# A change to a kernel

A Trainium2 kernel in raw Bass. Each change is traced through the code before it is run; then its result is given, and at the end why.

## The inputs

From the reference program:

~~~python
D_MODEL = 1024
BATCH = 1
SEQ = 1024
DEPTH = 2
DEC_BATCH = 8
DEC_SEQ = 8
PAST_LEN = 2048
PAGE_SIZE = 128
HEAD_DIM = 64
MIX_WIDTH = D_MODEL
EPS = 1e-6
A_WIDTH = MIX_WIDTH // 4
A_BLOCKS = A_WIDTH // HEAD_DIM
A_BLOCK = A_WIDTH // A_BLOCKS
CONV_W = 4
RG_C = 8.0
B_HEADS = (MIX_WIDTH // 2) // HEAD_DIM
B_KV_HEADS = B_HEADS // 2
B_GROUP = B_HEADS // B_KV_HEADS
B_WIDTH = B_HEADS * HEAD_DIM
ROPE_DIM = HEAD_DIM // 4
ROPE_THETA = 500000.0
IDX_HEADS = 4
IDX_DIM = 64
TOPK_MAX = 256
Q_BLOCK = 128
C_WIDTH = MIX_WIDTH - A_WIDTH - B_WIDTH
C_HEADS = 4
C_DV = C_WIDTH // C_HEADS
C_DK = C_DV // 2
GATE_RANK = 16
GATE_TAU = 16.0
CHUNK = 64
D_FF = 4 * D_MODEL
IN_SPLITS = (A_WIDTH, A_WIDTH,
             B_HEADS * HEAD_DIM, B_KV_HEADS * HEAD_DIM, B_KV_HEADS * HEAD_DIM,
             IDX_HEADS * IDX_DIM, IDX_DIM, IDX_HEADS,
             C_HEADS * C_DK, C_HEADS * C_DK, C_WIDTH, C_WIDTH, GATE_RANK)
N_IN = sum(IN_SPLITS)
~~~

The reference program's inputs, by name, type and shape:

~~~text
x_prompt: float32 [1, 1024, 1024]
x_sample: float32 [8, 8, 1024]
cache_k: float32 [2, 160, 128, 4, 64]
cache_v: float32 [2, 160, 128, 4, 64]
cache_ki: float32 [2, 160, 128, 64]
state_conv: float32 [2, 8, 3, 256]
state_rglru: float32 [2, 8, 256]
state_gla: float32 [2, 8, 4, 32, 64]
page_table: int32 [8, 16]
norm_mix: float32 [2, 1024]
w_in: float32 [2, 1024, 2644]
conv_w: float32 [2, 4, 256]
conv_b: float32 [2, 256]
rg_wa: float32 [2, 4, 64, 64]
rg_ba: float32 [2, 256]
rg_wx: float32 [2, 4, 64, 64]
rg_bx: float32 [2, 256]
rg_lambda: float32 [2, 256]
q_norm: float32 [2, 64]
k_norm: float32 [2, 64]
gla_wa2: float32 [2, 16, 128]
gla_ba: float32 [2, 128]
gla_norm: float32 [2, 64]
w_out: float32 [2, 1024, 1024]
norm_mlp: float32 [2, 1024]
w_up: float32 [2, 1024, 4096]
w_down: float32 [2, 4096, 1024]
~~~

## The kernel

This version passes the check below. Parts that the changes do not touch are left out, as marked.

~~~python
from contextlib import ExitStack
import numpy as np
import concourse.bass as bass
from concourse import mybir
F32, U32, I32 = mybir.dt.float32, mybir.dt.uint32, mybir.dt.int32
ALU, ACT = mybir.AluOpType, mybir.ActivationFunctionType
AXX = mybir.AxisListType.X
P = 128
DM, DEPTH, NIN, DFF = 1024, 2, 2644, 4096
NT = 8
SEQ = NT * P
SB, ST = 8, 8
SR = SB * ST
TOK = SEQ + SR
NPAGE, TOPK = 16, 256
SW = NPAGE * P + SR
NEG, LOW = -1e30, -3e38
EPS = 1e-6
C_AG, C_CQ, C_Q, C_K, C_QI, C_CV, C_CA = 0, 1860, 512, 1024, 1536, 2116, 2628
TILES = NT + 1
FB = 8
TGROUPS = [(0, 512), (512, 512), (1024, 64)]
PROJ = ("x0", "x1", "C0", "C1", "G0", "G1", "G2", "G3")
def rows(t):
    return P if t < NT else SR
def width(t):
    return (t + 1) * P
def chunks(w):
    return [(c, min(512, w - c)) for c in range(0, w, 512)]
def plan():
    act, dve = [], []
    for l in range(DEPTH):
# ... lines 33 to 67 left out
        for bp in range(4):
            dve += [(l, "s", f"mk{bp}.{c}") for c in range(5)]
            act += [(l, "s", f"PT{bp}.{k}") for k in range(5)]
            act.append((l, "s", f"ot{bp}"))
        for t in range(TILES):
            dve += [(l, t, "r0"), (l, t, "r1")]
            act += [(l, t, "m0"), (l, t, "m1")]
        for f in range(FB):
            act += [(l, f, f"up{i}.{g}") for i in range(4) for g in range(3)]
            dve += [(l, f, f"dn{t}.{n}") for t in range(TILES) for n in range(2)]
    return {k: n for n, k in enumerate(act)}, {k: n for n, k in enumerate(dve)}
def consts():
    parts = {}
    q, s = np.arange(P)[:, None], np.arange(P)[None, :]
    parts["ident"] = (q == s) * 1.0
    parts["keep01"] = (q <= s) * 1.0
    parts["bias"] = np.where(s <= q, 0.0, NEG)
    b, u = q[:SR] // ST, s[:, :SR] // ST
    parts["keep01s"] = ((b == u) & (q[:SR] <= s[:, :SR])) * 1.0
    parts["biass"] = np.where((b == u) & (s[:, :SR] <= q[:SR]), 0.0, NEG)
    parts["bcol"] = np.tile(np.repeat(np.eye(SB), ST, axis=1).reshape(1, SB * SR), (P, 1))
    parts["brow"] = np.repeat(np.eye(SB), ST, axis=0)
    parts["cont"] = np.tile((np.arange(SR) % ST != 0) * 1.0, (P, 1))
    r = np.arange(P)
    selm = np.zeros((SR, 4, P))
    for bp in range(4):
        selm[(2 * bp + r // 64) * ST + r % ST, bp, r] = 1
    parts["selm"] = selm.reshape(SR, 4 * P)
    selh = np.zeros((SR, 2, 4, P))
    for g in range(2):
        selh[(4 * g + r // 32) * ST + r % ST, g, (r % 32) // ST, r] = 1
    parts["selh"] = selh.reshape(SR, 8 * P)
    pos = np.concatenate([np.arange(SEQ), NPAGE * P + np.tile(np.arange(ST), SB)]).astype(np.float32)
    inv = np.float32(500000.0) ** (-(np.arange(8, dtype=np.float32) * np.float32(2) / np.float32(16)))
    ang = pos[:, None] * inv[None, :].astype(np.float32)
    cs = np.zeros((TILES * P, 16))
    cs[:TOK, :8], cs[:TOK, 8:] = np.cos(ang), np.sin(ang)
    parts["rope"] = cs.reshape(TILES, P, 16).transpose(1, 0, 2).reshape(P, TILES * 16)
    at, cols = {}, 0
    for n in sorted(parts, key=lambda n: n in ("selm", "selh")):
        at[n] = (cols, parts[n].shape[1])
        cols += parts[n].shape[1]
    out = np.zeros((P, cols), np.float32)
    for n, a in parts.items():
        out[:a.shape[0], at[n][0]:at[n][0] + a.shape[1]] = a
    return at, out
def program(nc, D, O, const_at, all_cols):
    const_cols = const_at["selm"][0]
    A_AT, D_AT = plan()
    NW = 8 + 4 + 4 + 4 + 2 + 8
    def TT3(l, phase3, t):
        return (2 * l + phase3) * TILES + t
# ... lines 120 to 127 left out
                i += 4 * len(chunks(width(s))) if 2 <= s < NT else 0
            if 1 <= s <= NT:
                n += 1
                Y_ST[l, s - 1] = n
    ctx = ExitStack()
    with ctx, nc.allow_non_contiguous_dma(reason="short vectors and states, element by element"):
        ARENA = 53215 - 128 - const_cols - 8
        arena = ctx.enter_context(nc.sbuf_tensor("arena", [P, ARENA], F32))
        cst = ctx.enter_context(nc.sbuf_tensor("cst", [P, const_cols], F32))
        top = [0]
        def area(*dims):
            n = int(np.prod(dims))
            a = arena[:, top[0]:top[0] + n]
            top[0] += n
            assert top[0] <= ARENA, top[0]
            return view(a, dims)
        def view(a, dims):
            if len(dims) == 2:
                return a.rearrange("p (a b) -> p a b", a=dims[0])
            if len(dims) == 3:
                return a.rearrange("p (a b c) -> p a b c", a=dims[0], b=dims[1])
            if len(dims) == 4:
                return a.rearrange("p (a b c d) -> p a b c d", a=dims[0], b=dims[1], c=dims[2])
            return a
        def cs(name):
            c, w = const_at[name]
            return cst[:, c:c + w]
        ident = cs("ident")
        small = area(256)
        topk_st = area(16).bitcast(U32)
        half = area(16)
        bits = small[:, 0:8].bitcast(U32)
        KTn = area(2, SR)
        Vn = area(256)
        QIs = area(8, 4, 8)
        kiTn = area(SR)
        wca = area(2, 20)
        QT = area(2, 4, P)
        yT = area(2, 8, P)
# ... lines 167 to 177 left out
        KT = area(2, SEQ)
        kiT = area(SEQ)
        V = area(NT, 256)
# ... lines 181 to 203 left out
        EE = area(2, P)
# ... lines 205 to 208 left out
        AT = area(4, P)
        osb = area(256)
        osq = sq.rearrange("p a b -> p (a b)")[:, 512:768]
        S = area(64)
        SBD = area(4, 64)
# ... lines 214 to 219 left out
        PT = area(1, 8, P)
# ... lines 221 to 224 left out
        top[0] = start12
# ... lines 226 to 233 left out
        scoreS = area(SW)
        eqS = area(SW)
        osS = area(P)
        dwi = area(4, SR)
        WiSel = area(2, SR)
        sel = area(12 * P)
        top[0] = 512
        xall = area(TILES, DM)
        xmT = area(8, TOK)
        wup = area(2, 8, 512)
        wdn = area(2, 4, DM)
        hid = area(2, 4, TOK)
        wout = view(arena[:, top[0] - 2 * 4 * TOK:top[0] - 2 * 4 * TOK + 8 * DM], (8, DM))
        gml = area(DM)
        xm = area(DM)
        yTl = area(2, 8, P)
        ptab = ctx.enter_context(nc.sbuf_tensor("ptab", [1, SB * NPAGE], I32))
        bank = [ctx.enter_context(nc.psum_tensor(f"bank{i}", [P, 512], F32)) for i in range(8)]
        x_scr = nc.dram_tensor("x_scratch", (TOK, DM), F32).ap()
        y_scr = nc.dram_tensor("y_scratch", (TILES, P, 8 * P), F32).ap()
        def sem(name):
            return ctx.enter_context(nc.semaphore(name))
        s_cst, s_w, s_x, s_st = sem("consts_in"), sem("weights_in"), [sem("x_in0"), sem("x_in1")], sem("sample_state_in")
        s_met = sem("phase_met")
        s_full_a, s_evac = sem("act_bank_full"), sem("act_bank_evacuated")
        s_full_d, s_took = sem("dve_bank_full"), sem("dve_bank_taken")
# ... lines 260 to 269 left out
        s_wi, s_wis, s_msk, s_nbs, s_ps, s_pvs, s_os = (sem("diag_wi"), sem("wisel_ready"), sem("sample_mask"), sem("smax_ready"),
                                                        sem("sprobs_ready"), sem("spv_done"), sem("so_ready"))
        s_pt, s_sel = sem("page_table_in"), sem("selectors_in")
        s_kiraw = [sem(f"ki_pages_in{i}") for i in range(4)]
        s_Kraw = [sem(f"k_pages_in{i}") for i in range(4)]
        s_V = [sem(f"v_pages_in{i}") for i in range(4)]
        s_wo, s_wup, s_wdn = sem("wout_in"), [sem("wup_in0"), sem("wup_in1")], [sem("wdn_in0"), sem("wdn_in1")]
        s_y = [sem("y_in0"), sem("y_in1")]
        s_hid, s_upd = sem("hidden_squared"), sem("up_block_done")
        s_stx = sem("x_stored")
        s_sp, s_vec, s_kds = sem("softplus_ready"), sem("gate_vectors_ready"), sem("decayed_keys_ready")
        s_hwi = sem("half_score_summed")
        block = ctx.enter_context(nc.Block())
        met = {}
        def meet(eng, name):
            met[name] = met.get(name, 0) + 1
            eng.drain().then_inc(s_met, 1)
            eng.wait_ge(s_met, 5 * met[name])
        def T(l, t):
            return l * TILES + t
        def x_src(l, t):
            if l == 0:
                return D["x_prompt"].rearrange("a (t p) d -> (a t) p d", p=P)[t] if t < NT else D["x_sample"].rearrange("a b d -> (a b) d")
            return x_scr[t * P:t * P + rows(t), :]
        @block.sync
        def _(sp):
            sp.dma_start(cst[:, :], D["consts"][:, 0:const_cols]).then_inc(s_cst, 16)
            sp.dma_start(ptab[:, :], D["page_table"].rearrange("a b -> (a b)").unsqueeze(0)).then_inc(s_pt, 16)
            for l in range(DEPTH):
                def vec(dst, src):
                    sp.dma_start(dst, src).then_inc(s_w, 16)
                for c in range(8):
                    vec(w_in[:, c, :], D["w_in"][l, c * P:(c + 1) * P, :])
                vec(gmix, D["norm_mix"][l].partition_broadcast(P))
                vec(normw[:, 0, :], D["q_norm"][l].partition_broadcast(P))
                vec(normw[:, 1, :], D["k_norm"][l].partition_broadcast(P))
# ... lines 306 to 311 left out
                vec(wa2[0:16, :], D["gla_wa2"][l])
                sp.wait_ge(s_setup, l + 1)
                for w, n in enumerate(("rg_wa", "rg_wx")):
                    for k in range(4):
                        vec(bd[64 * (k % 2):64 * (k % 2) + 64, w, k // 2, 64 * (k % 2):64 * (k % 2) + 64], D[n][l, k])
                for h in range(2):
                    for b in range(SB):
                        sp.dma_start(axs[:, h, b, 0:3], D["state_conv"][l, b, :, h * P:(h + 1) * P].rearrange("j p -> p j")).then_inc(s_st, 16)
                    sp.dma_start(h0s[:, h, :], D["state_rglru"][l, :, h * P:(h + 1) * P].rearrange("b p -> p b")).then_inc(s_st, 16)
                sp.dma_start(Ss[:, :, :], D["state_gla"][l].rearrange("b h d v -> (h d) b v")).then_inc(s_st, 16)
                for t in range(TILES):
                    if t >= 2:
                        sp.wait_ge(s_full_a, A_AT[l, t - 2, "x1"] + 1)
                    sp.dma_start(xb[:rows(t), t % 2, :], x_src(l, t)).then_inc(s_x[t % 2], 16)
                meet(sp, "sp")
                sp.dma_start(sel, D["consts"][:, const_cols:all_cols]).then_inc(s_sel, 16)
                if l == 0:
                    sp.wait_ge(s_pt, 16)
                def page(b, n):
                    return sp.value_load(ptab[0:1, b * NPAGE + n:b * NPAGE + n + 1], min_val=0, max_val=D["cache_k"].shape[1] - 1)
                for n in range(4 * SB):
                    c, b = n // SB, n % SB
                    if n >= 4:
                        sp.wait_ge(s_full_a, A_AT[l, "s", f"kt{(n - 4) // 4}.{n % 4}"] + 1)
                    for k in range(4):
                        sp.dma_start(kiraw[:, n % 4, k, :], D["cache_ki"][l, bass.ds(page(b, 4 * c + k), 1), :, :].rearrange("a p d -> (a p) d")
                                     ).then_inc(s_kiraw[n % 4], 16)
                def load_k(bp):
                    for n in range(8 * bp, 8 * bp + 8):
                        c, j = n % 8 // 2, n % 2
                        if n >= 4:
                            o = n - 4
                            sp.wait_ge(s_full_a, A_AT[l, "s", f"Kt{o // 8 * 5 + o % 8 // 2}.{2 * (o % 2) + 1}"] + 1)
                        for k in range(4):
                            sp.dma_start(Kraw[:, n % 4, k, :], D["cache_k"][l, bass.ds(page(2 * bp + j, 4 * c + k), 1)].rearrange("a p h d -> (a p) (h d)")
                                         ).then_inc(s_Kraw[n % 4], 16)
                for bp in range(4):
                    load_k(bp)
                meet(sp, "sp")
                for c in range(8):
                    sp.dma_start(wout[:, c, :], D["w_out"][l, c * P:(c + 1) * P, :]).then_inc(s_wo, 16)
                sp.dma_start(gml, D["norm_mlp"][l].partition_broadcast(P)).then_inc(s_wo, 16)
                def load_block(f):
                    for c in range(8):
                        sp.dma_start(wup[:, f % 2, c, :], D["w_up"][l, c * P:(c + 1) * P, f * 512:(f + 1) * 512]).then_inc(s_wup[f % 2], 16)
                    for c in range(4):
                        sp.dma_start(wdn[:, f % 2, c, :], D["w_down"][l, f * 512 + c * P:f * 512 + (c + 1) * P, :]).then_inc(s_wdn[f % 2], 16)
                for t in range(TILES):
                    R = rows(t)
                    if t >= 2:
                        sp.wait_ge(s_full_d, D_AT[l, t - 2, "r1"] + 1)
                    sp.dma_start(yTl[:, t % 2, :, 0:R], y_scr[t].rearrange("p (c r) -> p c r", c=8)[:, :, 0:R]).then_inc(s_y[t % 2], 16)
                    sp.dma_start(xall[:R, t, :], x_src(l, t)).then_inc(s_y[t % 2], 16)
                    if t == 2:
                        load_block(0)
                        load_block(1)
                for f in range(2, FB):
                    sp.wait_ge(s_full_d, D_AT[l, f - 2, "dn8.1"] + 1)
                    load_block(f)
                meet(sp, "sp")
        @block.gpsimd
        def _(pool):
            pool.memset(half, -0.5)
            n_out = [0]
            def store(dst, src):
                pool.dma_start(dst, src).then_inc(s_out, 16)
                n_out[0] += 16
            def inv_root(dst, src, scale):
                pool.tensor_scalar(dst, src, scale, EPS, ALU.mult, ALU.add)
                pool.drain()
                return pool.tensor_tensor(dst, dst, half[:dst.shape[0], 0:dst.shape[1]], ALU.pow)
            pool.drain()
            for l in range(DEPTH):
                def rstd(t):
                    pool.wait_ge(s_ssq, TT3(l, 0, t) + 1)
                    inv_root(small[:rows(t), 16:17], small[:rows(t), 15:16], 1.0 / DM).then_inc(s_rstd, 1)
                rstd(0)
                for s in range(TILES + 1):
                    if s < TILES:
# ... lines 391 to 393 left out
                        pool.wait_ge(s_hb, T(l, t) + 1)
                        pool.wait_ge(s_evac, A_AT[l, t, "G1"] + 1)
                        k, ki = hb[:R, 8:12, :], hb[:R, 16, :]
                        if t < NT:
# ... lines 398 to 423 left out
                    if 1 <= s <= NT:
                        t = s - 1
                        pool.wait_ge(s_evac, A_AT[l, t, "yb"] + 1)
                        store(y_scr[t].rearrange("p (c r) -> p c r", c=8), yT[:, t % 2, :, :])
                        pool.wait_ge(s_out, n_out[0])
                        pool.sem_inc(s_stx, 1)
                meet(pool, "pool")
                if l == 0:
                    pool.wait_ge(s_pt, 16)
                def load_v(bp):
                    if bp >= 2:
                        pool.wait_ge(s_pvs, l * 4 + bp - 1)
                    for j in range(2):
                        q = 2 * (bp % 2) + j
                        for k in range(NPAGE):
                            pool.dma_start(Vb[:, q, k, :], D["cache_v"][l, bass.ds(pool.value_load(ptab[0:1, (2 * bp + j) * NPAGE + k:(2 * bp + j) * NPAGE + k + 1], min_val=0, max_val=D["cache_v"].shape[1] - 1), 1)].rearrange("a p h d -> (a p) (h d)")
                                         ).then_inc(s_V[q], 16)
                for bp in range(4):
                    load_v(bp)
                pool.wait_ge(s_evac, A_AT[l, "s", "ot3"] + 1)
                store(y_scr[NT].rearrange("p (c r) -> p c r", c=8)[:, :, 0:SR], yTs[:, :, :])
                pool.wait_ge(s_out, n_out[0])
                meet(pool, "pool")
                for t in range(TILES):
                    R = rows(t)
                    pool.wait_ge(s_ssq, TT3(l, 1, t) + 1)
                    inv_root(small[:R, 16:17], small[:R, 15:16], 1.0 / DM).then_inc(s_rstd, 1)
                for f in range(FB):
                    for i in range(4):
                        for g, (c0, w) in enumerate(TGROUPS):
                            pool.wait_ge(s_evac, A_AT[l, f, f"up{i}.{g}"] + 1)
                            ins = pool.tensor_tensor(hid[:, f % 2, i, c0:c0 + w], hid[:, f % 2, i, c0:c0 + w], hid[:, f % 2, i, c0:c0 + w], ALU.mult)
                    ins.then_inc(s_hid, 1)
                pool.wait_ge(s_took, D_AT[l, FB - 1, "dn8.1"] + 1)
                for t in range(TILES):
                    R = rows(t)
                    if l + 1 < DEPTH:
                        dst = x_scr[t * P:t * P + R, :]
                    else:
# ... lines 463 to 467 left out
        def _(act):
            def take(key):
                n = A_AT[key]
                act.wait_ge(s_full_a, n + 1)
                return bank[n % 4]
            def copy(dst, src, scale=1.0):
                return act.activation(dst, src, ACT.Copy, scale=scale)
            for l in range(DEPTH):
# ... lines 476 to 483 left out
                def square(t):
                    R = rows(t)
                    act.wait_ge(s_x[t % 2], 16 * (l * ((TILES + 1 - t % 2) // 2) + t // 2 + 1))
                    if t:
                        act.wait_ge(s_xn, TT3(l, 0, t))
                    act.activation(xnT[:R].rearrange("p a b -> p (a b)"), xb[:R, t % 2, :], ACT.Square, accum_out=small[:R, 15:16]).then_inc(s_ssq, 1)
                def project(t, i):
                    R = rows(t)
# ... lines 492 to 625 left out
                        def exp(h):
                            act.wait_ge(s_nb, (l * NT + t) * 8 + h + 1)
                            x = lg[:, h % 2, 0:width(t)]
                            act.activation(x, x, ACT.Exp, bias=small[:, 64 + h % 2:65 + h % 2], scale=0.125,
                                           accum_out=small[:, 80 + h:81 + h]).then_inc(s_p, 1)
# ... lines 631 to 646 left out
                for n in range(-1, 10):
# ... lines 648 to 651 left out
                    if n >= 0:
# ... lines 653 to 655 left out
                        elif n >= 2:
                            act.wait_ge(s_full_d, D_AT[l, "s", f"sc{n // 2 - 1}"] + 1)
                        b = take((l, "s", f"in{n}"))
                        act.activation(rls[:, n % 2, 0:w], b[:, 0:w], ACT.Relu, scale=0.125).then_inc(s_evac, 1)
                for m in range(-1, 20):
                    if m + 1 < 20 and (m + 1) % 5 < 4:
# ... lines 662 to 669 left out
                def sexp(bp):
                    act.wait_ge(s_nbs, l * 4 + bp + 1)
                    act.activation(lgS[:, bp, :], lgS[:, bp, :], ACT.Exp, bias=small[:, 116 + bp:117 + bp], scale=0.125,
                                   accum_out=small[:, 120 + bp:121 + bp]).then_inc(s_ps, 1)
# ... lines 674 to 693 left out
                meet(act, "act")
                for t in range(TILES):
                    R = rows(t)
                    act.wait_ge(s_took, D_AT[l, t, "r1"] + 1)
                    act.wait_ge(s_xn, TT3(l, 1, t))
                    if t:
                        act.wait_ge(s_full_a, A_AT[l, t - 1, "m1"] + 1)
                    act.activation(xm[:R], xall[:R, t, :], ACT.Square, accum_out=small[:R, 15:16]).then_inc(s_ssq, 1)
                    for i in range(2):
                        b = take((l, t, f"m{i}"))
                        copy(xmT[:, 4 * i:4 * i + 4, t * P:t * P + R], b[:, 0:4 * R].rearrange("p (c r) -> p c r", c=4)).then_inc(s_evac, 1)
                for f in range(FB):
                    if f >= 2:
                        act.wait_ge(s_full_d, D_AT[l, f - 2, "dn8.1"] + 1)
                    for i in range(4):
                        for g, (c0, w) in enumerate(TGROUPS):
                            b = take((l, f, f"up{i}.{g}"))
                            act.activation(hid[:, f % 2, i, c0:c0 + w], b[:, 0:w], ACT.Relu).then_inc(s_evac, 1)
                meet(act, "act")
        @block.tensor
        def _(pe):
            def a_bank(key):
                n = A_AT[key]
                if n >= 4:
                    pe.wait_ge(s_evac, n - 3)
                return bank[n % 4]
            def d_bank(key):
                n = D_AT[key]
                if n >= 3:
                    pe.wait_ge(s_took, n - 2)
                return bank[4 + n % 3]
            def evac(key):
                pe.wait_ge(s_evac, A_AT[key] + 1)
            mm, tr = pe.matmul, pe.transpose
            pe.wait_ge(s_cst, 16)
            for l in range(DEPTH):
                def project(t, i):
                    R = rows(t)
                    if i < 2:
# ... lines 733 to 735 left out
                        for c in range(4):
                            ins = tr(b[:, c * R:(c + 1) * R], xb[:R, t % 2, (4 * i + c) * P:(4 * i + c + 1) * P], ident[:R, :R])
                        ins.then_inc(s_full_a, 1)
                        return
                    if i == 2:
# ... lines 741 to 749 left out
                    else:
                        for o, c0, w in ([(0, C_Q, 512)], [(0, C_K, 512)], [(0, C_QI, 324), (324, C_CA, 16)], [(0, C_CV, 512)])[i - 4]:
                            for c in range(8):
                                ins = mm(b[:R, o:o + w], xnT[:, c, 0:R], w_in[:, c, c0:c0 + w], start=c == 0, stop=c == 7)
                    ins.then_inc(s_full_a, 1)
                for i in range(8):
                    project(0, i)
                for s in range(TILES + 1):
                    if s < TILES:
                        t, R = s, rows(s)
                        I = ident[:R, :R]
# ... lines 761 to 826 left out
                        def logits(h):
                            p, j, g = h // 4, h // 2 % 2, h % 2
                            for c, (c0, w) in enumerate(chunks(width(t))):
                                b = d_bank((l, t, f"qk{h}.{c}"))
                                mm(b[:, 0:w], QT[64 * j:64 * j + 64, t % 2, 2 * p + g, :], KT[64 * j:64 * j + 64, p, c0:c0 + w],
                                   start=True, stop=True).then_inc(s_full_d, 1)
# ... lines 833 to 868 left out
                def score(n):
                    c, g = n // 2, n % 2
                    w = 512 if c < 4 else SR
                    evac((l, "s", f"in{n}"))
                    if g == 0:
                        scb[0] = d_bank((l, "s", f"sc{c}"))
                    mm(scb[0][:SR, 0:w], WiSel[:, g, :], rls[:, g, 0:w], start=g == 0, stop=g == 1).then_inc(s_full_d if g else s_hwi, 1)
# ... lines 876 to 920 left out
                def spread_mask(bp):
                    for c in range(5):
                        w = 512 if c < 4 else SR
                        b = d_bank((l, "s", f"mk{bp}.{c}"))
                        mm(b[:, 0:w], selm[:SR, bp, :], scoreS[:SR, 512 * c:512 * c + w], start=True, stop=True).then_inc(s_full_d, 1)
                spread_mask(0)
                for bp in range(4):
# ... lines 928 to 930 left out
                    for k in range(5):
# ... lines 932 to 935 left out
                        else:
                            ins = tr(b[:SR, 0:P], lgS[:, bp, NPAGE * P:SW], ident)
                        ins.then_inc(s_full_a, 1)
                    evac((l, "s", f"PT{bp}.4"))
                    if bp == 0:
# ... lines 941 to 943 left out
                    for j in range(2):
                        pe.wait_ge(s_V[2 * (bp % 2) + j], 16 * NPAGE * (l * 2 + bp // 2 + 1))
                        for p in range(2):
                            r = 32 * (2 * j + p)
# ... lines 948 to 954 left out
                    b = a_bank((l, "s", f"ot{bp}"))
                    tr(b[:, 0:P], osS, ident).then_inc(s_full_a, 1)
                meet(pe, "pe")
                pe.wait_ge(s_wo, 16 * 9 * (l + 1))
                def norm_t(t):
                    R = rows(t)
                    pe.wait_ge(s_xn, TT3(l, 1, t) + 1)
                    for i in range(2):
                        b = a_bank((l, t, f"m{i}"))
                        for c in range(4):
                            ins = tr(b[:, c * R:(c + 1) * R], xm[:R, (4 * i + c) * P:(4 * i + c + 1) * P], ident[:R, :R])
                        ins.then_inc(s_full_a, 1)
                for t in range(TILES + 1):
                    if t < TILES:
                        R = rows(t)
                        pe.wait_ge(s_y[t % 2], 32 * (l * ((TILES + 1 - t % 2) // 2) + t // 2 + 1))
                        for n in range(2):
                            b = d_bank((l, t, f"r{n}"))
                            for c in range(8):
                                ins = mm(b[:R, :], yTl[:, t % 2, c, 0:R], wout[:, c, 512 * n:512 * n + 512], start=c == 0, stop=c == 7)
                            ins.then_inc(s_full_d, 1)
                    if t >= 1:
                        norm_t(t - 1)
                evac((l, TILES - 1, "m1"))
                def up(f):
                    pe.wait_ge(s_wup[f % 2], 16 * 8 * (l * 4 + f // 2 + 1))
                    for i in range(4):
                        for g, (c0, w) in enumerate(TGROUPS):
                            b = a_bank((l, f, f"up{i}.{g}"))
                            for c in range(8):
                                ins = mm(b[:, 0:w], wup[:, f % 2, c, i * P:(i + 1) * P], xmT[:, c, c0:c0 + w], start=c == 0, stop=c == 7)
                            ins.then_inc(s_full_a, 1)
                def down(f):
                    pe.wait_ge(s_wdn[f % 2], 16 * 4 * (l * 4 + f // 2 + 1))
                    pe.wait_ge(s_hid, l * FB + f + 1)
                    for t in range(TILES):
                        R = rows(t)
                        for n in range(2):
                            b = d_bank((l, f, f"dn{t}.{n}"))
                            for i in range(4):
                                ins = mm(b[:R, :], hid[:, f % 2, i, t * P:t * P + R], wdn[:, f % 2, i, 512 * n:512 * n + 512], start=i == 0, stop=i == 3)
                            ins.then_inc(s_full_d, 1)
                for f in range(FB + 1):
                    if f < FB:
                        up(f)
                    if f >= 1:
                        down(f - 1)
                meet(pe, "pe")
        @block.vector
        def _(v):
            D_ = v.drain
            tt, ts, stt, cp = v.tensor_tensor, v.tensor_scalar, v.scalar_tensor_tensor, v.tensor_copy
            def take(key):
                n = D_AT[key]
                v.wait_ge(s_full_d, n + 1)
                return bank[4 + n % 3]
            cf, ge = topk_st[:, 0:1], topk_st[:, 1:2]
            cnt, need = small[:, 10:11], small[:, 11:12]
            FIRST = bits[:, 0:1]
            def top_sign(sc, R, junk):
                ts(junk, sc, 0.0, None, ALU.is_ge, ALU.add, accum_out=cnt[:R])
                D_()
                ts(ge[:R], cnt[:R], TOPK - 0.5, None, ALU.is_ge)
                v.memset(cf[:R], 0xBFFFFFFF)
                D_()
                v.copy_predicated(cf[:R], ge[:R], FIRST[:R])
                D_()
            def top_bits(sc, R, junk, high, low):
                for k in range(high, low - 1, -1):
                    ts(junk, sc, cf[:R].bitcast(F32), None, ALU.is_ge, ALU.add, accum_out=cnt[:R])
                    D_()
                    ts(ge[:R], cnt[:R], TOPK - 0.5, float(1 << k), ALU.is_lt, ALU.mult)
                    D_()
                    stt(cf[:R], ge[:R], (1 << k) >> 1, cf[:R], ALU.bitwise_xor, ALU.bitwise_xor)
                    D_()
# ... lines 1030 to 1044 left out
            for l in range(DEPTH):
# ... lines 1046 to 1062 left out
                def norm_x(t):
                    R = rows(t)
                    v.wait_ge(s_rstd, TT3(l, 0, t) + 1)
                    v.wait_ge(s_x[t % 2], 16 * (l * ((TILES + 1 - t % 2) // 2) + t // 2 + 1))
                    stt(xb[:R, t % 2, :], xb[:R, t % 2, :], small[:R, 16:17], gmix[:R], ALU.mult, ALU.mult).then_inc(s_xn, 1)
# ... lines 1068 to 1105 left out
                            def xs(j):
                                return ax[:, h, j:j + P] if t < NT else axs[:, h, :, j:j + ST]
# ... lines 1108 to 1281 left out
                for c in range(5):
                    b = take((l, "s", f"sc{c}"))
                    if c < 4:
                        cp(scoreS[:SR, 512 * c:512 * c + 512], b[:SR, :]).then_inc(s_took, 1)
                    else:
                        tt(scoreS[:SR, 2048:SW], b[:SR, 0:SR], cs("biass")[:SR], ALU.add).then_inc(s_took, 1)
                D_()
                top_sign(scoreS[:SR], SR, eqS[:SR])
                top_bits(scoreS[:SR], SR, eqS[:SR], 30, 0)
                top_mask(scoreS[:SR], SR, eqS[:SR], PTs.rearrange("p a b -> p (a b)")[:SR, 0:SW]).then_inc(s_msk, 1)
                def masked_max(bp):
                    m0 = 128 + 5 * bp
                    v.wait_ge(s_evac, A_AT[l, "s", f"lg{5 * bp + 4}"] + 1)
                    for c in range(5):
                        w = 512 if c < 4 else SR
                        x = lgS[:, bp, 512 * c:512 * c + w]
                        b = take((l, "s", f"mk{bp}.{c}"))
                        v.tensor_tensor_reduce(out=x, in0=b[:, 0:w], in1=x, scale=1.0, scalar=LOW, op0=ALU.add, op1=ALU.max,
                                               accum_out=small[:, m0 + c:m0 + c + 1]).then_inc(s_took, 1)
                    D_()
                    v.tensor_reduce(small[:, 150 + bp:151 + bp], small[:, m0:m0 + 5], AXX, ALU.max)
# ... lines 1303 to 1305 left out
                for bp in range(4):
# ... lines 1307 to 1312 left out
                    if bp:
                        v.wait_ge(s_full_a, A_AT[l, "s", f"ot{bp - 1}"] + 1)
                    ts(osS, bank[7][:, 0:P], small[:, 160 + bp:161 + bp], None, ALU.mult).then_inc(s_os, 1)
                meet(v, "dve")
                def norm(t):
                    R = rows(t)
                    v.wait_ge(s_rstd, TT3(l, 1, t) + 1)
                    stt(xm[:R], xall[:R, t, :], small[:R, 16:17], gml[:R], ALU.mult, ALU.mult).then_inc(s_xn, 1)
                v.wait_ge(s_wo, 16 * 9 * (l + 1))
                for t in range(TILES + 1):
                    if t < TILES:
                        R = rows(t)
                        for n in range(2):
                            b = take((l, t, f"r{n}"))
                            v.wait_ge(s_y[t % 2], 32 * (l * ((TILES + 1 - t % 2) // 2) + t // 2 + 1))
                            x = xall[:R, t, 512 * n:512 * n + 512]
                            tt(x, x, b[:R, :], ALU.add).then_inc(s_took, 1)
                    if t >= 1:
                        norm(t - 1)
                for f in range(FB):
                    for t in range(TILES):
                        R = rows(t)
                        for n in range(2):
                            b = take((l, f, f"dn{t}.{n}"))
                            x = xall[:R, t, 512 * n:512 * n + 512]
                            tt(x, x, b[:R, :], ALU.add).then_inc(s_took, 1)
                meet(v, "dve")
_OUTS = [("y_prompt", (1, SEQ, DM)), ("y_sample", (SB, ST, DM)), ("k_prompt", (DEPTH, 1, SEQ, 4, 64)), ("v_prompt", (DEPTH, 1, SEQ, 4, 64)),
         ("ki_prompt", (DEPTH, 1, SEQ, 64)), ("conv_prompt", (DEPTH, 1, 3, 256)), ("h_prompt", (DEPTH, 1, 256)), ("gla_prompt", (DEPTH, 1, 4, 32, 64)),
         ("k_sample", (DEPTH, SB, ST, 4, 64)), ("v_sample", (DEPTH, SB, ST, 4, 64)), ("ki_sample", (DEPTH, SB, ST, 64)),
         ("conv_sample", (DEPTH, SB, 3, 256)), ("h_sample", (DEPTH, SB, 256)), ("gla_sample", (DEPTH, SB, 4, 32, 64))]
_INS = ["x_prompt", "x_sample", "cache_k", "cache_v", "cache_ki", "state_conv", "state_rglru", "state_gla", "page_table", "norm_mix", "w_in", "conv_w",
        "conv_b", "rg_wa", "rg_ba", "rg_wx", "rg_bx", "rg_lambda", "q_norm", "k_norm", "gla_wa2", "gla_ba", "gla_norm", "w_out", "norm_mlp", "w_up", "w_down"]
def kernel(**inputs):
# ... lines 1347 to 1350 left out
    arrays, D, O = {}, {}, {}
# ... lines 1352 to 1354 left out
    for name in _INS + ["consts"]:
        a = arrays[f"in_{name}"]
        D[name] = nc.dram_tensor(f"in_{name}", a.shape, mybir.dt.from_np(a.dtype), kind="ExternalInput").ap()
    for name, shape in _OUTS:
        O[name] = nc.dram_tensor(f"out_{name}", shape, F32, kind="ExternalOutput").ap()
# ... lines 1360 to 1363 left out
~~~

## The check

Each version is built for the chip and then run in the instruction-level simulator with its race detector on. The run must end, and the outputs must be finite and agree with the reference within bounds. A version can fail by a data race, a semaphore race, a deadlock, NaN or inf, wrong values, a read of memory that it has not written, or a refusal by the build. The simulator fills memory that was never written with NaN and refuses most reads of bytes that still belong to an earlier tile. The race detector takes semaphore waits and drains, with what follows from them, as order. Queue order serves between TensorE's matmuls and transposes, except in the row-tile case below; on another engine it does not order a compute instruction's write after an earlier compute instruction's read, whatever the distance. It also counts as data races, when nothing orders them, two engines on one PSUM bank and 32-partition quadrant, reads included; two matmuls from different row tiles of one tiling mode into one bank and quadrant; and two Pool instructions in which different Q7 cores both read or both write the same 16 partitions, the cores being counted from each operand's start partition. A wait on an engine's compute instruction covers its earlier compute instructions. Most reads of SBUF or PSUM bytes last written under another tensor's name are refused, padding included.

## Change 1, to the kernel above

~~~diff
--- before.py
+++ after.py
@@ -2,7 +2,7 @@
 import numpy as np
 import concourse.bass as bass
 from concourse import mybir
-F32, U32, I32 = mybir.dt.float32, mybir.dt.uint32, mybir.dt.int32
+F32, F32R, U32, I32 = mybir.dt.float32, mybir.dt.float32r, mybir.dt.uint32, mybir.dt.int32
 ALU, ACT = mybir.AluOpType, mybir.ActivationFunctionType
 AXX = mybir.AxisListType.X
 P = 128
@@ -18,7 +18,7 @@
 EPS = 1e-6
 C_AG, C_CQ, C_Q, C_K, C_QI, C_CV, C_CA = 0, 1860, 512, 1024, 1536, 2116, 2628
 TILES = NT + 1
-FB = 8
+FB = 16
 TGROUPS = [(0, 512), (512, 512), (1024, 64)]
 PROJ = ("x0", "x1", "C0", "C1", "G0", "G1", "G2", "G3")
 def rows(t):
@@ -71,9 +71,11 @@
             act.append((l, "s", f"ot{bp}"))
         for t in range(TILES):
             dve += [(l, t, "r0"), (l, t, "r1")]
-            act += [(l, t, "m0"), (l, t, "m1")]
+            if t:
+                dve += [(l, t - 1, "m0"), (l, t - 1, "m1")]
+        dve += [(l, TILES - 1, "m0"), (l, TILES - 1, "m1")]
         for f in range(FB):
-            act += [(l, f, f"up{i}.{g}") for i in range(4) for g in range(3)]
+            act += [(l, f, f"up{i}.{g}") for i in range(2) for g in range(3)]
             dve += [(l, f, f"dn{t}.{n}") for t in range(TILES) for n in range(2)]
     return {k: n for n, k in enumerate(act)}, {k: n for n, k in enumerate(dve)}
 def consts():
@@ -131,7 +133,8 @@
                 Y_ST[l, s - 1] = n
     ctx = ExitStack()
     with ctx, nc.allow_non_contiguous_dma(reason="short vectors and states, element by element"):
-        ARENA = 53215 - 128 - const_cols - 8
+        ARENA = 53215 - const_cols - 8
+        arena_at = nc.sbuf_base
         arena = ctx.enter_context(nc.sbuf_tensor("arena", [P, ARENA], F32))
         cst = ctx.enter_context(nc.sbuf_tensor("cst", [P, const_cols], F32))
         top = [0]
@@ -157,6 +160,7 @@
         topk_st = area(16).bitcast(U32)
         half = area(16)
         bits = small[:, 0:8].bitcast(U32)
+        ptab = area(SB * NPAGE)[0:1, :].bitcast(I32)
         KTn = area(2, SR)
         Vn = area(256)
         QIs = area(8, 4, 8)
@@ -237,17 +241,29 @@
         dwi = area(4, SR)
         WiSel = area(2, SR)
         sel = area(12 * P)
-        top[0] = 512
+        top[0] = 288
         xall = area(TILES, DM)
-        xmT = area(8, TOK)
-        wup = area(2, 8, 512)
-        wdn = area(2, 4, DM)
-        hid = area(2, 4, TOK)
-        wout = view(arena[:, top[0] - 2 * 4 * TOK:top[0] - 2 * 4 * TOK + 8 * DM], (8, DM))
+        raw = area(2048)
+        hraw = area(2, TOK)
+        split_at = top[0]
+        wout = area(8, DM)
         gml = area(DM)
         xm = area(DM)
         yTl = area(2, 8, P)
-        ptab = ctx.enter_context(nc.sbuf_tensor("ptab", [1, SB * NPAGE], I32))
+        top[0] = split_at
+        def split_pair(name, *dims):
+            out = []
+            for part in ("hi", "lo"):
+                n = int(np.prod(dims))
+                a = nc.alloc_sbuf_tensor_at(f"{name}_{part}", [P, n], F32R, offset=arena_at + 4 * top[0])
+                out.append(view(a[:, :], dims))
+                top[0] += n
+            return out
+        wup = split_pair("w_up", 2, 8, 256)
+        wdn = split_pair("w_down", 2, 2, DM)
+        hid = split_pair("hidden", 2, TOK)
+        xmT = split_pair("xT", 8, TOK)
+        assert top[0] <= ARENA
         bank = [ctx.enter_context(nc.psum_tensor(f"bank{i}", [P, 512], F32)) for i in range(8)]
         x_scr = nc.dram_tensor("x_scratch", (TOK, DM), F32).ap()
         y_scr = nc.dram_tensor("y_scratch", (TILES, P, 8 * P), F32).ap()
@@ -273,9 +289,9 @@
         s_kiraw = [sem(f"ki_pages_in{i}") for i in range(4)]
         s_Kraw = [sem(f"k_pages_in{i}") for i in range(4)]
         s_V = [sem(f"v_pages_in{i}") for i in range(4)]
-        s_wo, s_wup, s_wdn = sem("wout_in"), [sem("wup_in0"), sem("wup_in1")], [sem("wdn_in0"), sem("wdn_in1")]
+        s_wo, s_raw, s_whi, s_wsplit = sem("wout_in"), sem("raw_weights_in"), sem("weights_hi"), sem("weights_split")
         s_y = [sem("y_in0"), sem("y_in1")]
-        s_hid, s_upd = sem("hidden_squared"), sem("up_block_done")
+        s_hsq, s_hhi, s_hid, s_xT = sem("hidden_squared"), sem("hidden_hi"), sem("hidden_split"), sem("xT_split")
         s_stx = sem("x_stored")
         s_sp, s_vec, s_kds = sem("softplus_ready"), sem("gate_vectors_ready"), sem("decayed_keys_ready")
         s_hwi = sem("half_score_summed")
@@ -294,8 +310,8 @@
         @block.sync
         def _(sp):
             sp.dma_start(cst[:, :], D["consts"][:, 0:const_cols]).then_inc(s_cst, 16)
-            sp.dma_start(ptab[:, :], D["page_table"].rearrange("a b -> (a b)").unsqueeze(0)).then_inc(s_pt, 16)
             for l in range(DEPTH):
+                sp.dma_start(ptab, D["page_table"].rearrange("a b -> (a b)").unsqueeze(0)).then_inc(s_pt, 16)
                 def vec(dst, src):
                     sp.dma_start(dst, src).then_inc(s_w, 16)
                 for c in range(8):
@@ -325,8 +341,7 @@
                     sp.dma_start(xb[:rows(t), t % 2, :], x_src(l, t)).then_inc(s_x[t % 2], 16)
                 meet(sp, "sp")
                 sp.dma_start(sel, D["consts"][:, const_cols:all_cols]).then_inc(s_sel, 16)
-                if l == 0:
-                    sp.wait_ge(s_pt, 16)
+                sp.wait_ge(s_pt, 16 * (l + 1))
                 def page(b, n):
                     return sp.value_load(ptab[0:1, b * NPAGE + n:b * NPAGE + n + 1], min_val=0, max_val=D["cache_k"].shape[1] - 1)
                 for n in range(4 * SB):
@@ -351,23 +366,24 @@
                 for c in range(8):
                     sp.dma_start(wout[:, c, :], D["w_out"][l, c * P:(c + 1) * P, :]).then_inc(s_wo, 16)
                 sp.dma_start(gml, D["norm_mlp"][l].partition_broadcast(P)).then_inc(s_wo, 16)
-                def load_block(f):
-                    for c in range(8):
-                        sp.dma_start(wup[:, f % 2, c, :], D["w_up"][l, c * P:(c + 1) * P, f * 512:(f + 1) * 512]).then_inc(s_wup[f % 2], 16)
-                    for c in range(4):
-                        sp.dma_start(wdn[:, f % 2, c, :], D["w_down"][l, f * 512 + c * P:f * 512 + (c + 1) * P, :]).then_inc(s_wdn[f % 2], 16)
+                def load_half(w):
+                    f = w // 2
+                    if w:
+                        sp.wait_ge(s_wsplit, l * 2 * FB + w)
+                    if w % 2 == 0:
+                        sp.dma_start(view(raw, (8, 256)), D["w_up"][l, :, f * 256:(f + 1) * 256].rearrange("(c p) n -> p c n", p=P)).then_inc(s_raw, 16)
+                    else:
+                        sp.dma_start(view(raw, (2, DM)), D["w_down"][l, f * 256:(f + 1) * 256, :].rearrange("(c p) n -> p c n", p=P)).then_inc(s_raw, 16)
                 for t in range(TILES):
                     R = rows(t)
                     if t >= 2:
                         sp.wait_ge(s_full_d, D_AT[l, t - 2, "r1"] + 1)
                     sp.dma_start(yTl[:, t % 2, :, 0:R], y_scr[t].rearrange("p (c r) -> p c r", c=8)[:, :, 0:R]).then_inc(s_y[t % 2], 16)
                     sp.dma_start(xall[:R, t, :], x_src(l, t)).then_inc(s_y[t % 2], 16)
-                    if t == 2:
-                        load_block(0)
-                        load_block(1)
-                for f in range(2, FB):
-                    sp.wait_ge(s_full_d, D_AT[l, f - 2, "dn8.1"] + 1)
-                    load_block(f)
+                    if t == 1:
+                        load_half(0)
+                for w in range(1, 2 * FB):
+                    load_half(w)
                 meet(sp, "sp")
         @block.gpsimd
         def _(pool):
@@ -428,8 +444,7 @@
                         pool.wait_ge(s_out, n_out[0])
                         pool.sem_inc(s_stx, 1)
                 meet(pool, "pool")
-                if l == 0:
-                    pool.wait_ge(s_pt, 16)
+                pool.wait_ge(s_pt, 16 * (l + 1))
                 def load_v(bp):
                     if bp >= 2:
                         pool.wait_ge(s_pvs, l * 4 + bp - 1)
@@ -449,11 +464,9 @@
                     pool.wait_ge(s_ssq, TT3(l, 1, t) + 1)
                     inv_root(small[:R, 16:17], small[:R, 15:16], 1.0 / DM).then_inc(s_rstd, 1)
                 for f in range(FB):
-                    for i in range(4):
-                        for g, (c0, w) in enumerate(TGROUPS):
-                            pool.wait_ge(s_evac, A_AT[l, f, f"up{i}.{g}"] + 1)
-                            ins = pool.tensor_tensor(hid[:, f % 2, i, c0:c0 + w], hid[:, f % 2, i, c0:c0 + w], hid[:, f % 2, i, c0:c0 + w], ALU.mult)
-                    ins.then_inc(s_hid, 1)
+                    for i in range(2):
+                        pool.wait_ge(s_evac, A_AT[l, f, f"up{i}.2"] + 1)
+                        pool.tensor_tensor(hraw[:, i, :], hraw[:, i, :], hraw[:, i, :], ALU.mult).then_inc(s_hsq, 1)
                 pool.wait_ge(s_took, D_AT[l, FB - 1, "dn8.1"] + 1)
                 for t in range(TILES):
                     R = rows(t)
@@ -697,18 +710,39 @@
                     act.wait_ge(s_took, D_AT[l, t, "r1"] + 1)
                     act.wait_ge(s_xn, TT3(l, 1, t))
                     if t:
-                        act.wait_ge(s_full_a, A_AT[l, t - 1, "m1"] + 1)
+                        act.wait_ge(s_full_d, D_AT[l, t - 1, "m1"] + 1)
                     act.activation(xm[:R], xall[:R, t, :], ACT.Square, accum_out=small[:R, 15:16]).then_inc(s_ssq, 1)
+                def split_w(w):
+                    f = w // 2
+                    act.wait_ge(s_raw, 16 * (l * 2 * FB + w + 1))
+                    if f >= 2:
+                        if w % 2 == 0:
+                            act.wait_ge(s_full_a, A_AT[l, f - 2, "up1.2"] + 1)
+                        else:
+                            act.wait_ge(s_full_d, D_AT[l, f - 2, "dn8.1"] + 1)
+                    if w % 2 == 0:
+                        copy(wup[0][:, f % 2, :, :], view(raw, (8, 256))).then_inc(s_whi, 1)
+                    else:
+                        copy(wdn[0][:, f % 2, :, :], view(raw, (2, DM))).then_inc(s_whi, 1)
+                act.wait_ge(s_full_d, D_AT[l, TILES - 1, "m1"] + 1)
+                split_w(0)
+                split_w(1)
+                for f in range(FB):
                     for i in range(2):
-                        b = take((l, t, f"m{i}"))
-                        copy(xmT[:, 4 * i:4 * i + 4, t * P:t * P + R], b[:, 0:4 * R].rearrange("p (c r) -> p c r", c=4)).then_inc(s_evac, 1)
-                for f in range(FB):
-                    if f >= 2:
-                        act.wait_ge(s_full_d, D_AT[l, f - 2, "dn8.1"] + 1)
-                    for i in range(4):
+                        if f:
+                            act.wait_ge(s_hid, (l * FB + f - 1) * 2 + i + 1)
                         for g, (c0, w) in enumerate(TGROUPS):
                             b = take((l, f, f"up{i}.{g}"))
-                            act.activation(hid[:, f % 2, i, c0:c0 + w], b[:, 0:w], ACT.Relu).then_inc(s_evac, 1)
+                            act.activation(hraw[:, i, c0:c0 + w], b[:, 0:w], ACT.Relu).then_inc(s_evac, 1)
+                    if f + 1 < FB:
+                        split_w(2 * f + 2)
+                    if f:
+                        act.wait_ge(s_full_d, D_AT[l, f - 1, "dn8.1"] + 1)
+                    for i in range(2):
+                        act.wait_ge(s_hsq, (l * FB + f) * 2 + i + 1)
+                        copy(hid[0][:, i, :], hraw[:, i, :]).then_inc(s_hhi, 1)
+                    if f + 1 < FB:
+                        split_w(2 * f + 3)
                 meet(act, "act")
         @block.tensor
         def _(pe):
@@ -960,10 +994,10 @@
                     R = rows(t)
                     pe.wait_ge(s_xn, TT3(l, 1, t) + 1)
                     for i in range(2):
-                        b = a_bank((l, t, f"m{i}"))
+                        b = d_bank((l, t, f"m{i}"))
                         for c in range(4):
                             ins = tr(b[:, c * R:(c + 1) * R], xm[:R, (4 * i + c) * P:(4 * i + c + 1) * P], ident[:R, :R])
-                        ins.then_inc(s_full_a, 1)
+                        ins.then_inc(s_full_d, 1)
                 for t in range(TILES + 1):
                     if t < TILES:
                         R = rows(t)
@@ -975,24 +1009,28 @@
                             ins.then_inc(s_full_d, 1)
                     if t >= 1:
                         norm_t(t - 1)
-                evac((l, TILES - 1, "m1"))
+                pe.wait_ge(s_xT, 2 * TILES * (l + 1))
+                def passes(out, a, b, first, last):
+                    mm(out, a[0], b[0], start=first, stop=False)
+                    mm(out, a[0], b[1], start=False, stop=False)
+                    return mm(out, a[1], b[0], start=False, stop=last)
                 def up(f):
-                    pe.wait_ge(s_wup[f % 2], 16 * 8 * (l * 4 + f // 2 + 1))
-                    for i in range(4):
+                    pe.wait_ge(s_wsplit, (l * FB + f) * 2 + 1)
+                    for i in range(2):
                         for g, (c0, w) in enumerate(TGROUPS):
                             b = a_bank((l, f, f"up{i}.{g}"))
                             for c in range(8):
-                                ins = mm(b[:, 0:w], wup[:, f % 2, c, i * P:(i + 1) * P], xmT[:, c, c0:c0 + w], start=c == 0, stop=c == 7)
+                                ins = passes(b[:, 0:w], [x[:, f % 2, c, i * P:(i + 1) * P] for x in wup], [x[:, c, c0:c0 + w] for x in xmT], c == 0, c == 7)
                             ins.then_inc(s_full_a, 1)
                 def down(f):
-                    pe.wait_ge(s_wdn[f % 2], 16 * 4 * (l * 4 + f // 2 + 1))
-                    pe.wait_ge(s_hid, l * FB + f + 1)
+                    pe.wait_ge(s_wsplit, (l * FB + f) * 2 + 2)
+                    pe.wait_ge(s_hid, (l * FB + f) * 2 + 2)
                     for t in range(TILES):
-                        R = rows(t)
+                        c0 = t * P if t < NT else TOK - P
                         for n in range(2):
                             b = d_bank((l, f, f"dn{t}.{n}"))
-                            for i in range(4):
-                                ins = mm(b[:R, :], hid[:, f % 2, i, t * P:t * P + R], wdn[:, f % 2, i, 512 * n:512 * n + 512], start=i == 0, stop=i == 3)
+                            for i in range(2):
+                                ins = passes(b[:, :], [x[:, i, c0:c0 + P] for x in hid], [x[:, f % 2, i, 512 * n:512 * n + 512] for x in wdn], i == 0, i == 1)
                             ins.then_inc(s_full_d, 1)
                 for f in range(FB + 1):
                     if f < FB:
@@ -1319,6 +1357,22 @@
                     v.wait_ge(s_rstd, TT3(l, 1, t) + 1)
                     stt(xm[:R], xall[:R, t, :], small[:R, 16:17], gml[:R], ALU.mult, ALU.mult).then_inc(s_xn, 1)
                 v.wait_ge(s_wo, 16 * 9 * (l + 1))
+                def split_x(t):
+                    R = rows(t)
+                    for i in range(2):
+                        b = take((l, t, f"m{i}"))
+                        src = b[:, 0:4 * R].rearrange("p (c r) -> p c r", c=4)
+                        hi, lo = (x[:, 4 * i:4 * i + 4, t * P:t * P + R] for x in xmT)
+                        cp(hi, src)
+                        D_()
+                        tt(lo, src, hi.bitcast(F32), ALU.subtract).then_inc(s_took, 1)
+                    D_()
+                    v.memset(small[:, 100:101], 0.0).then_inc(s_xT, 2)
+                def split_w(w):
+                    f = w // 2
+                    v.wait_ge(s_whi, l * 2 * FB + w + 1)
+                    hi, lo = ((x[:, f % 2, :, :]) for x in (wup if w % 2 == 0 else wdn))
+                    tt(lo, view(raw, (8, 256) if w % 2 == 0 else (2, DM)), hi.bitcast(F32), ALU.subtract).then_inc(s_wsplit, 1)
                 for t in range(TILES + 1):
                     if t < TILES:
                         R = rows(t)
@@ -1327,15 +1381,25 @@
                             v.wait_ge(s_y[t % 2], 32 * (l * ((TILES + 1 - t % 2) // 2) + t // 2 + 1))
                             x = xall[:R, t, 512 * n:512 * n + 512]
                             tt(x, x, b[:R, :], ALU.add).then_inc(s_took, 1)
-                    if t >= 1:
+                    if 1 <= t <= TILES:
                         norm(t - 1)
+                        split_x(t - 1)
+                split_w(0)
+                split_w(1)
                 for f in range(FB):
+                    if f + 1 < FB:
+                        split_w(2 * f + 2)
+                    for i in range(2):
+                        v.wait_ge(s_hhi, (l * FB + f) * 2 + i + 1)
+                        tt(hid[1][:, i, :], hraw[:, i, :], hid[0][:, i, :].bitcast(F32), ALU.subtract).then_inc(s_hid, 1)
+                    if f + 1 < FB:
+                        split_w(2 * f + 3)
                     for t in range(TILES):
                         R = rows(t)
                         for n in range(2):
                             b = take((l, f, f"dn{t}.{n}"))
                             x = xall[:R, t, 512 * n:512 * n + 512]
-                            tt(x, x, b[:R, :], ALU.add).then_inc(s_took, 1)
+                            tt(x, x, b[P - R:P, :], ALU.add).then_inc(s_took, 1)
                 meet(v, "dve")
 _OUTS = [("y_prompt", (1, SEQ, DM)), ("y_sample", (SB, ST, DM)), ("k_prompt", (DEPTH, 1, SEQ, 4, 64)), ("v_prompt", (DEPTH, 1, SEQ, 4, 64)),
          ("ki_prompt", (DEPTH, 1, SEQ, 64)), ("conv_prompt", (DEPTH, 1, 3, 256)), ("h_prompt", (DEPTH, 1, 256)), ("gla_prompt", (DEPTH, 1, 4, 32, 64)),
~~~

### Trace

1. Hunks in order.
   - `F32R` is added and `FB` becomes 16. `plan` moves m0/m1 to the DVE list and leaves two `up` row blocks per f.
   - `ARENA` gains 128 words, `arena_at` is taken, and `ptab` becomes an arena area.
   - Phase 3 starts at 288 with `raw` and `hraw`; hi/lo F32R tensors overlay the arena.
   - New semaphores: `s_raw, s_whi, s_wsplit, s_hsq, s_hhi, s_xT`.
   - SP loads `ptab` per layer and half blocks through `raw`. Pool squares `hraw`. ACT makes the hi parts of the weights and the hidden block, DVE makes their lo parts and both parts of xT, and PE does three passes.
   - The last dn tile uses 128 columns, and DVE reads `b[P - R:P, :]`.

2. Space. The constants are 64+512+128+64+8+64+128+128+144 = 1240 columns (`brow` is 64 by 8), so ARENA = 51967. Phase 3: 288 + 9216 (xall) = 9504; raw ends at 11552; hraw ends at 13728 = `split_at`. wup takes 2*4096 (21920), wdn 2*4096 (30112), hid 2*2176 (34464), xmT 2*8704 (51872), which is below 51967. The earlier areas move up by 128 words and ARENA grew by 128. Arena plus constants is 53207 words, or 212828 bytes, against about 208 KiB; the separate 512-byte ptab is gone, so the total is unchanged.

3. Does the lower start, 288, damage something persistent? small 256, topk_st 16 and half 16 end at exactly 288. `ptab` lies at 288..416, under xall. Its readers are SP and Pool `value_load`s before the second `meet`, and xall DMAs start after it. Layer 1 reloads it after the final `meet`, and both readers wait for `16 * (l + 1)`. The Pool's stores out of xall must be complete by then; their tail is in left-out lines, though `x_src` of layer 1 needs the same thing. Closed as far as printed.

4. Aliasing inside phase 3. wout, gml, xm and yTl occupy 13728..26016, under wup (hi and lo) and wdn hi; xmT, from 34464, is clear of them. The first writer is ACT `split_w(0)`, after `act.wait_ge(s_full_d, D_AT[l, TILES - 1, "m1"] + 1)`. That PE transpose follows all wout and yTl matmuls in order and came after `s_xn` of norm(8), the last gml read. DVE's lo half of wup waits on `s_whi`, so it inherits this order. Each F32R tensor is written under its own name before PE reads it: 1088 columns of xmT from nine tiles (8*128+64), and 1088 of hid.
   In layer 1 arena bytes were last written under F32R names. Printed inputs are loaded again, and a set-once region above 288 is not visible in the printed lines. Some setup lines are left out.

5. Do the bank orders agree? The plan gives r0 r1 (t=0); r0 r1 (t=1), m0 m1 (t=0); finally m0 m1 of tile 8. PE runs r then `norm_t(t - 1)`. DVE takes r0, r1, then norm and `split_x(t - 1)`. The sequences match. For t=1: PE's m0 needs `s_xn` of norm(0), which DVE does after taking r1 of t=1, already issued by PE. norm(0) needs Pool's rstd, from ACT's Square(0), which needs r1 of tile 0. There is no cycle. Square(t) overwrites xm after `m1` of t-1 is transposed.

6. `split_x`: cp to hi, `D_()`, then tt reads PSUM and hi, an allowed pair with one PSUM input. `s_took` rises on the tt, after cp has finished, so PE cannot reuse the bank early. A drain then precedes the memset that adds 2 to `s_xT`; 9*2 = 18 meets PE's `2 * TILES * (l + 1)`. DVE alone increments it.

7. Weight staging. Load w waits for `s_wsplit` at l*32+w, so DVE has read raw for w-1, and DVE had waited for ACT's `s_whi`. One DMA is in flight on `s_raw`, so 16*(32l+w+1) is unambiguous.
   Trip w=4 (f=2, slot 0): ACT waits for `up1.2` of f=0, so PE has finished hi and lo there. Trip w=5 waits for dn8.1 of f=0. Last, w=31 waits for dn8.1 of f=13. Layer 1 starts again after the meet at 32.

8. Hidden block. f=0: ACT Relu fills hraw; Pool waits for `up{i}.2`, squares and adds `s_hsq`; ACT copies hi and adds `s_hhi`; DVE subtracts and adds `s_hid`. f=1, i=0: ACT waits for `s_hid` >= 1 before overwriting hraw, which orders Pool, its own copy and DVE. The copy into hid[0] waits for dn8.1 of f-1, and DVE's lo follows `s_hhi`. At f=15 the values are 31 and 32, and PE awaits 32.

9. Is there a deadlock among up(1), down(0) and the splits? PE: up(0), up(1), down(0). up(1) needs `s_wsplit` 3: DVE `split_w(2)` follows ACT's, placed after Relu f=0. up(1) has six outputs on four banks; ACT drains them once `s_hid` is 2, which DVE gives before taking any dn. DVE `split_w(3)` needs ACT's `split_w(3)`, which follows the f=0 copies. ACT at f=1 does `split_w(4)`, whose load needs `s_wsplit` 4, given before DVE's dn takes. It then awaits dn8.1 of f=0, for which PE and DVE are free. A middle trip f repeats this. At f=15 neither split is called, and PE's last down(15) needs `s_wsplit` 32. No cycle.

10. The last dn tile: c0 = 960, columns 960..1087, so PSUM rows 64..127 are the 64 sample rows. `b[64:128]` is added to xall rows 0..63. One input is PSUM and one SBUF, so the Trainium skill's Vector-engine hazard for two SBUF inputs in different quadrants does not apply. All 128 columns of hid are written.

11. Passes. Only the first of 24 (up) or 6 (down) matmuls carries start, and each group owns its bank; by the Trainium skill's PSUM page the rest then accumulate. Omitting lo*lo loses only a second-order term. Operands are F32R in SBUF, written as F32R by ACT and DVE. The Trainium skill does not state float32r's rounding, nor whether the builder takes the overlay; that remains the open risk, with top-k flips in layer 1 small.

12. Removed waits: `evac(... "m1")` is replaced by `s_xT`; the old `s_wup`/`s_wdn` waits by `s_wsplit`. The final `s_took` wait in Pool still covers all adds into xall.

13. Weighing: no fault found. The riskiest new access is ACT's first write to w_up_hi over wout, closed by the wait on `m1` of the last tile. Residual doubts are the builder's view of overlays and left-out set-once regions. A pass is forecast.

Verdict before the run: it passes the check (chance of passing: 77 in 100).

### Result

The version was refused by the build.

~~~text
AssertionError: SBUF tensor w_up_hi_49 offset=71393 not aligned to 32
  line 1424, in kernel: program(nc, D, O, const_at, table.shape[1])
  line 262, in program: wup = split_pair("w_up", 2, 8, 256)
  line 258, in split_pair: a = nc.alloc_sbuf_tensor_at(f"{name}_{part}", [P, n], F32R, offset=arena_at + 4 * top[0])
~~~

## Trying a fix

The build refuses the first overlay, `w_up_hi`, because its offset, 71393, is not a multiple of 32. The offset is `arena_at + 4 * top[0]`. Here `top[0]` is `split_at`, 13728 words or 54912 bytes, so `arena_at` is 16481, one byte past 16480. The added line `arena_at = nc.sbuf_base` records the free pointer before `arena` is allocated; the allocator likely rounds it up for the tensor itself. A repair can supply the aligned start, 16512. Rounding at that one line serves all eight overlays: `split_at` and the part lengths 4096, 4096, 2176 and 8704 words are multiples of 8 words, so every later offset stays aligned. Rounding down would risk placing `w_up_hi` over the end of `hraw`. No other printed line uses a raw base.

~~~diff
--- before.py
+++ after.py
@@ -135,5 +135,5 @@
     with ctx, nc.allow_non_contiguous_dma(reason="short vectors and states, element by element"):
         ARENA = 53215 - const_cols - 8
-        arena_at = nc.sbuf_base
+        arena_at = (nc.sbuf_base + 31) // 32 * 32
         arena = ctx.enter_context(nc.sbuf_tensor("arena", [P, ARENA], F32))
         cst = ctx.enter_context(nc.sbuf_tensor("cst", [P, const_cols], F32))
~~~

The first offset becomes 16512 + 54912 = 71424, which is 2232 times 32, and the other seven follow in multiples of 32. The overlays end at word 51872, inside the arena's 51967. With `cst` aligned after the arena, the total ends at 229344 of 229376 bytes. What remains is whether the builder accepts the overlap and float32r operands, and whether left-out lines read a set-once region in layer 1. The traced waits seem sound, so a pass is likelier. Chance of passing: 75 in 100.

The patched version was refused by the build.

~~~text
DOES NOT COMPILE: (TensorTensor: I-37264)Source Kernel "kernel:"File "kernel.py",line 1375 [INTERNAL_ERROR] [NCC_IBIR228] State buffer allocation failed: total size of tensors that need to be allocated in state buffer to execute I-37264 exceeds state buffer per-partition capacity.
Total accessed bytes per partition: 240644
Tensor details:
arena: 207868 Bytes per Partition and total of: 26607104 Bytes in SB
w_up_hi_49: 16384 Bytes per Partition and total of: 2097152 Bytes in SB
w_up_lo_50: 16384 Bytes per Partition and total of: 2097152 Bytes in SB
SB partition size: 229376
[cut]
~~~

### A second try, on top of the first

The alignment fault is gone; a second refusal that it hid now shows. For I-37264, at line 1375, the builder adds up whole tensors the instruction touches: `arena` 207868, `w_up_hi` 16384, `w_up_lo` 16384, with 8 bytes more making 240644, against 229376. The overlap is not credited. Those three names point to the subtraction in DVE's `split_w`, which reads `raw` out of `arena`; for `wdn` the sum is as large. The rest of the message is cut. The subtraction must therefore not name `arena`. A separate `raw` tensor supplies that. Placed after `xmT`, it lies clear of `wout` through `yTl`, still live when `load_half(0)` starts. The hidden subtraction, 207868 + 2 * 8704 = 225276, fits, and `split_x` names no arena bytes.

~~~diff
--- before.py
+++ after.py
@@ -244,5 +244,4 @@
         top[0] = 288
         xall = area(TILES, DM)
-        raw = area(2048)
         hraw = area(2, TOK)
         split_at = top[0]
@@ -264,4 +263,6 @@
         hid = split_pair("hidden", 2, TOK)
         xmT = split_pair("xT", 8, TOK)
+        raw = nc.alloc_sbuf_tensor_at("raw_weights", [P, 2048], F32, offset=arena_at + 4 * top[0])[:, :]
+        top[0] += 2048
         assert top[0] <= ARENA
         bank = [ctx.enter_context(nc.psum_tensor(f"bank{i}", [P, 512], F32)) for i in range(8)]
~~~

The weight subtraction now touches 8192 + 2 * 16384 = 40960 bytes, and ACT's weight copies touch less. `split_at` falls to 11680, `yTl` ends at 23968, and `raw` takes 49824..51872, below 51967; every start is a multiple of 8 words. The load order and waits are unchanged. Left are later refusals, such as of float32r operands, and reads in layer 1 of bytes last written under an overlay's name. These leave a pass somewhat likelier than not. Chance of passing: 69 in 100.

The patched version passed the check.

The pass confirms both refusals cured, by the rounded base and the separate `raw`; the patched version was not run on a chip. Nothing of the change is given up. Placing `raw` last, not where it stood, was not tested alone. "must therefore not name `arena`" is too strong: one tensor per slot gives 207868 + 2 * 8192, which fits. "`split_x` names no arena bytes" is false of its `memset`, which writes `small`.

## Why change 1 failed

Two rules decide the case, both from the builder's messages. A tensor placed by hand needs an offset that is a multiple of the placement's alignment, here 32. One instruction's tensors must together fit a partition, each counted at its whole size, even where they share bytes.

Before the change every such area was a view of `arena`: no printed line gave a byte offset, and an instruction counted the arena once, however many areas it used.

On a chip. The build refuses this version, so no program exists and nothing reaches a chip.

The trace in hindsight. Step 2's sums are right, but it stopped short. It added the areas up in words and compared a total with about 208 KiB, but never formed the byte offset `arena_at + 4 * top[0]`. Nor did it ask what one instruction names: a subtraction from `raw` into a hi/lo pair brings in the whole arena beside both overlays.

Step 1 noted that `arena_at` is taken, and no step questioned the unrounded `arena_at = nc.sbuf_base` as an origin. The value itself appears only through the message. Step 4 examined the overlay for order and names while assuming that both kinds of tensor share one origin. Step 13's "no fault found" and its forecast of a pass are therefore false.

Steps 11 and 13 left the builder's view of the overlay as an open doubt without testing an offset or a size, so that does not count as the finding. The deciding synchronisation steps, 4, 8 and 9, hold: the patched version passes with the same waits, though `raw` and the tensors after it lie elsewhere.

To carry over. When a change places tensors by explicit offset, write each offset in bytes, base included, and check that it is a multiple of the placement's alignment. Then add up, at full size, the tensors that each instruction names: overlapping ones may be counted separately.
